# A change to a kernel

A Trainium2 kernel in raw Bass. Each change is traced through the code before it is run; then its result is given, and at the end why.

## The inputs

From the reference program:

~~~python
D_MODEL = 1024
BATCH = 1
SEQ = 512
DEPTH = 2
D_BRANCH = 512
M_HEADS = 4
M_HEAD_DIM = D_BRANCH // M_HEADS
M_CHUNK = 64
M_CONV = 4
R_BLOCKS = 8
R_BLOCK_DIM = D_BRANCH // R_BLOCKS
R_CONV = 4
R_C = 8.0
A_HEADS = 8
A_HEAD_DIM = D_BRANCH // A_HEADS
IDX_HEADS = 8
IDX_DIM = 64
TOPK_MAX = 256
Q_BLOCK = 128
ROPE_THETA = 10000.0
D_FF = 3 * D_MODEL
FFN_CONV = 3
EPS = 1e-6
IN_SPLITS = (
    2 * D_BRANCH,
    D_BRANCH,
    D_BRANCH,
    M_HEADS,
    M_HEADS,
    D_BRANCH,
    D_BRANCH,
    D_BRANCH,
    D_BRANCH,
    D_BRANCH,
    IDX_HEADS * IDX_DIM,
    IDX_DIM,
    IDX_HEADS,
    3 * D_MODEL,
)
N_IN = sum(IN_SPLITS)
CHUNK = 64
D_RWKV = D_MODEL // 2
HEAD_SIZE = 64
N_HEADS = D_RWKV // HEAD_SIZE
D_DECAY_LORA = max(32, int(round(1.8 * D_MODEL ** 0.5 / 32)) * 32)
D_AAA_LORA = max(32, int(round(1.8 * D_MODEL ** 0.5 / 32)) * 32)
D_MV_LORA = max(32, int(round(0.7 * D_MODEL ** 0.5 / 32)) * 32)
D_POOL = D_MODEL // 2
N_MOD = 6 * D_MODEL
def setup_inputs(seed=0):
    out = dict(first_inputs(seed))
    for name, value in second_inputs(seed + 1).items():
        if name != "x":
            out[name + "_2"] = value
    return out
def setup_inputs(seed=0):
    import zlib
    import numpy as np
    out = dict(_drawn_inputs(seed))
    spreads = {}
    factors = {'mlstm_conv_b': 5.5,
     'mlstm_i_bias': 64.0,
     'mlstm_norm': 5.305,
     'rglru_b_a': 44.713,
     'rglru_b_x': 23.775,
     'ffn_conv_b': 3.239,
     'norm_final': 2.729,
     'v_down_2': 2.987,
     'mu_v_2': 7.021,
     'w_up_2': 8.0,
     'a0_2': 8.0,
     'v0_2': 64.0,
     'v_up_2': 2.956,
     'k_k_2': 15.22,
     'k_a_2': 4.192,
     'lnx_g_2': 10.987,
     'lnx_b_2': 60.595,
     'pool_scale_2': 9.388,
     'norm_ffn': 4.118,
     'norm2_g_2': 3.491}
    for name, (base, spread) in spreads.items():
        noise = np.random.default_rng([zlib.crc32(name.encode()), seed]).standard_normal(out[name].shape)
        drawn = base * np.exp(spread * noise) if base else spread * noise
        out[name] = __import__('jax').numpy.asarray(drawn.astype(out[name].dtype))
    for name, factor in factors.items():
        out[name] = (out[name] * factor).astype(out[name].dtype)
    return out
~~~

## The kernel

This version passes the check below. Parts that the changes do not touch are left out, as marked.

~~~python
import math
from collections import namedtuple
from contextlib import ExitStack, contextmanager
import numpy as np
import concourse.bass as bass
from concourse import mybir
FP32 = mybir.dt.float32
FP32R = mybir.dt.float32r
ALU = mybir.AluOpType
ACT = mybir.ActivationFunctionType
AX = mybir.AxisListType
P = 128
D = 1024
S = 512
DEPTH = 2
KD = D // P
ST = S // P
# ... lines 18 to 31 left out
CH = 64
NCH = S // CH
NP = 4
# ... lines 35 to 43 left out
    cols = {}
# ... lines 45 to 71 left out
class Core:
# ... lines 73 to 79 left out
    def sem(self, name):
        if name not in self.sems:
            if name not in self.idle and self.made < self.MOST:
                self.idle[name] = self.ctx.enter_context(self.nc.semaphore(name))
                self.made += 1
            self.sems[name] = self.idle.pop(name if name in self.idle else next(iter(self.idle)))
        if name not in self.used and not name.startswith(self.LASTING):
            self.used.append(name)
        return self.sems[name]
    @contextmanager
    def stage(self):
# ... lines 91 to 93 left out
        first = [n for n in nums if n - 1 not in nums]
        last = [n for n in nums if n + 1 not in nums]
# ... lines 96 to 108 left out
        self.core = core
# ... lines 110 to 177 left out
        after = self.sections[at + len(names):at + len(names) + 1] if more else []
# ... lines 179 to 193 left out
class Kernel:
# ... lines 195 to 204 left out
        self.core = core = Core(nc, ctx)
# ... lines 206 to 210 left out
        self.cols = core.sb("param_cols", [P, 2, P])
        self.small = core.sb("small", [P, 300])
        flat = core.sb("arena", [P, 52 * S + 16])
        self.arena = flat[:, 0:52 * S].rearrange("p (a n) -> p a n", n=S)
# ... lines 215 to 217 left out
        self.pad = [pads[:, 0:S + 16], pads[:, 600:600 + S + 16]]
        self.ps = ctx.enter_context(nc.psum_tensor("banks", [P, 8, S], FP32))
# ... lines 220 to 226 left out
    def c(self, name):
        a, b = CONST_COLS[name]
        return self.const[:, a:b]
    def col(self, name, j=0):
# ... lines 231 to 238 left out
    def params(self, bank=5):
        nc, core, ps = self.nc, self.core, self.ps
# ... lines 241 to 308 left out
        sem = self.core.sem
# ... lines 310 to 337 left out
    def sum_columns(self, pe, n, sq, cols, first, last):
# ... lines 339 to 341 left out
        for t in range(ST):
            ins = self.nc.tensor.matmul(self.ps[:, 4 + t, 0:w], sq[:, t * P:t * P + P], cols,
# ... lines 344 to 347 left out
    def spread_pe(self, pe, n, rstd, bank, wait=True):
        if wait:
            pe.wait_ge(n.rstd, 1)
        for t in range(ST):
            ins = self.nc.tensor.matmul(self.ps[:, bank, t * P:t * P + P], rstd[:, t:t + 1].to_broadcast([P, P]),
                                        self.c("ident"), start=True, stop=True)
        ins.then_inc(n.spread, 1)
# ... lines 355 to 433 left out
    def merge(self, srcs, gate, acc_at, prod_at, out, first_bank=None, last_gates=None):
        nc, core, ring, ps, A = self.nc, self.core, self.ring, self.ps, self.arena
        u = self.u0["branch"]
        sem = core.sem
# ... lines 438 to 444 left out
        def act_part(act):
            for b in range(n_br):
# ... lines 447 to 449 left out
                if b or not first_made:
                    nc.scalar.activation(dst, self.tiles(srcs[b], 4), ACT.Copy).then_inc(y_hi, 1)
# ... lines 452 to 486 left out
        def dve_part(dve):
            def lo_of(b):
                dve.wait_ge(y_hi, b + 1 - first_made)
                hl = slice(4 * (b % 2), 4 * (b % 2) + 4)
                nc.vector.tensor_tensor(self.lo[:, hl, :], self.tiles(srcs[b], 4),
                                        self.hi[:, hl, :].bitcast(FP32), ALU.subtract).then_inc(y_lo, 1)
# ... lines 493 to 526 left out
class Outer:
    def __init__(self, k, tag, name, pairs, source, base=0, gate=None, first=2, cut=False):
        self.cut, self.tag = cut, tag
        self.k, self.pairs, self.source, self.base, self.gate, self.first = k, pairs, source, base, gate, first
# ... lines 531 to 545 left out
    def hi(self, act, i, s):
        self.k.nc.scalar.activation(self.k.hi[:, self.at(i, s), :], self.source(i, s), ACT.Copy).then_inc(self.hi_ok, 1)
    def lo(self, dve, i, s):
        k = self.k
        dve.wait_ge(self.hi_ok, i * 2 + (s + 1))
        k.nc.vector.tensor_tensor(k.lo[:, self.at(i, s), :], self.source(i, s), k.hi[:, self.at(i, s), :].bitcast(FP32),
                                  ALU.subtract).then_inc(self.lo_ok, 1)
    def slot_pe(self, pe, i, s, first):
# ... lines 554 to 559 left out
        for kk in range(width):
            op = self.base + 2 * s + kk
            for m in range(KD):
# ... lines 563 to 565 left out
                ins = three_pass(k.nc, k.ps[:, m, :], (wh[:, kk, cols], wl[:, kk, cols]),
                                 (k.hi[:, op, :], k.lo[:, op, :]), first and kk == 0, False)
                if kk == 0 and m == 0:
                    ins.then_inc(ring.tile[s], 1)
                elif kk == width - 1 and m == KD - 1:
                    ins.then_inc(ring.done[s], 1)
    def last_pe(self, pe, between):
# ... lines 573 to 577 left out
        for n, m in enumerate(self.order):
            cols = slice(m * P, m * P + P)
            for kk in (0, 1):
                op = self.base + 2 * s + kk
                ins = three_pass(k.nc, k.ps[:, m, :], (wh[:, kk, cols], wl[:, kk, cols]),
                                 (k.hi[:, op, :], k.lo[:, op, :]), False, kk == 1)
                if n == 0 and kk == 0:
                    ins.then_inc(ring.tile[s], 1)
                elif n == KD - 1 and kk == 1:
                    ins.then_inc(ring.done[s], 1)
                elif kk == 1:
                    ins.then_inc(self.tile_ok, 1)
            between(n)
    def early(self):
        last = self.pairs - 1
# ... lines 593 to 691 left out
    def norm_twice(self, nxt):
        k, n, last_u = self.k, self.n, self.u0 + self.pairs
        ps, nc = k.ps, k.nc
# ... lines 695 to 735 left out
        def final_x(dve):
            dve.wait_ge(n.spread, 2)
            for m in range(KD):
                g = nxt.col("first_gain", m)
                ins = nc.vector.scalar_tensor_tensor(k.x[:, m, :], k.x[:, m, :], g, ps[:, 5, :], ALU.mult, ALU.mult)
            ins.then_inc(k.core.sem("x_final"), 1)
# ... lines 742 to 744 left out
class First(Kernel):
    AQ, AK, AV, QI, KI, SC, YB, T = 0, 4, 8, 12, 16, 17, 21, 25
# ... lines 747 to 819 left out
    def top_rounds(self, dve, qt, r0, r1):
        A, w, best = self.arena, (qt + 1) * P, self.small[:, 0:8]
        total = A[:, self.SC + qt, 0:w]
        left = A[:, self.SC, 2 * P:2 * P + w] if qt == 1 else A[:, self.AV + 2, 0:w]
# ... lines 824 to 831 left out
    def branch_inputs(self, n, rope_dram, small_dram, before, after=None, raw=None):
        nc, core, ring, ps, A = self.nc, self.core, self.ring, self.ps, self.arena
        u, sem, pad = self.u0, core.sem, self.pad
# ... lines 835 to 853 left out
        LT = [A[:, self.QI + 1 + i, :] for i in range(3)]
# ... lines 855 to 862 left out
        pad_zero, pad_ok, conv_ok, silu_ok = sem("pad_zero"), sem("pad_ok"), sem("conv_ok"), sem("silu_ok")
        bias_in, wax_in, mv_ok, mo_ok, rg_ok = sem("bias_in"), sem("lru_w_in"), sem("mv_ok"), sem("mo_ok"), sem("rg_ok")
        neg_abs, soft, am_rows, am_t, am_ok, enm_ok = (sem("forget_abs"), sem("softplus"), sem("am_rows"),
                                                       sem("am_transposed"), sem("am_ok"), sem("exp_neg_m"))
# ... lines 867 to 1043 left out
        def rope_act(act, i, u_, b):
            self.wait_tile(act, u_, b)
            act.wait_ge(turn_used, i)
            for q in range(4):
                ins = nc.scalar.activation(turned[b % 2][32 * q:32 * q + 32, :],
                                           ps[32 * swapped(q):32 * swapped(q) + 32, b, :], ACT.Copy)
            ins.then_inc(turn_ok, 1)
# ... lines 1051 to 1059 left out
        def pad_act(act, i, u_, b):
# ... lines 1061 to 1063 left out
            nc.scalar.activation(pad[b % 2][:, 3:3 + S], ps[:, b, :], ACT.Copy).then_inc(ring.bank_free[b], 1)
# ... lines 1065 to 1074 left out
        def lru_gates_act(act, j):
# ... lines 1076 to 1080 left out
            for m, name in ((0, "lru_ba"), (1, "lru_bx")):
                for q in (0, 1):
                    r = slice(64 * q, 64 * q + 64)
                    ins = nc.scalar.activation(LT[m][r, :], ps[64 * m:64 * m + 64, 4 + q, :], ACT.Sigmoid,
                                               bias=self.col(name, j)[r, :])
                ins.then_inc(rl_ok, 1)
# ... lines 1087 to 1096 left out
        def act_part(act):
# ... lines 1098 to 1100 left out
            for q in range(4):
                ins = nc.scalar.activation(turned[1][32 * q:32 * q + 32, :],
                                           ps[32 * swapped(q):32 * swapped(q) + 32, 1, :], ACT.Copy)
            ins.then_inc(turn_ok, 1)
# ... lines 1105 to 1147 left out
            for b in range(4):
                self.wait_tile(act, u["mv"], 3)
                nc.scalar.activation(self.values[:, b, :, 0:P], ps[:, b, :].rearrange("p (h d) -> p h d", h=4),
                                     ACT.Copy).then_inc(ring.bank_free[b], 1)
# ... lines 1152 to 1195 left out
            for h in (0, 1):
# ... lines 1197 to 1201 left out
                nc.scalar.activation(A[:, self.YA + h, :], ps[:, turn_bank[h], :], ACT.Copy,
                                     scale=self.col("mlstm_norm", h)).then_inc(yt_used, 1)
            for b in range(4):
                self.wait_tile(act, u["av"], 3)
                nc.scalar.activation(A[:, self.AV + b, :], ps[:, b, :], ACT.Copy).then_inc(ring.bank_free[b], 1)
        tt_, ts_, stt_ = nc.vector.tensor_tensor, nc.vector.tensor_scalar, nc.vector.scalar_tensor_tensor
# ... lines 1208 to 1213 left out
        def forget_dve(dve):
# ... lines 1215 to 1221 left out
            stt_(R2, R0, -1.0, R0, ALU.mult, ALU.max).then_inc(neg_abs, 1)
# ... lines 1223 to 1237 left out
        def index_sum(dve, qt, hs):
            w = (qt + 1) * P
            total = A[:, self.SC + qt, 0:w]
            for h in hs:
# ... lines 1242 to 1246 left out
                else:
                    stt_(total, relu[c % 2][:, 0:w], g, total, ALU.mult, ALU.add).then_inc(relu_used, 1)
# ... lines 1249 to 1253 left out
        def conv_dve(dve, i, b, w, j, dst, taps, jw):
# ... lines 1255 to 1257 left out
            for t in range(1, taps):
                dve.drain()
                ins = stt_(dst, src[:, t:t + S], self.col(w + "_w", jw + t * self.conv_tiles[w]), dst,
                           ALU.mult, ALU.add)
            ins.then_inc(conv_ok, 1)
        def gap_dve(dve, h):
# ... lines 1264 to 1266 left out
            for j in range(ST):
                e = prob[:, off[j]:off[j] + S - j * P]
                ts_(e, ps[:, 7, j * P:S], am[:, j, h:h + 1], 0.0, ALU.subtract, ALU.max).then_inc(gap, 1)
        def prob_dve(dve, h):
            for j in range(ST):
# ... lines 1272 to 1277 left out
                stt_(e, score_at[j], SCALE, e, ALU.mult, ALU.mult).then_inc(p_ok, 1)
        def value_dve(dve, h):
            head = lambda v: v[:, 4 * h:4 * h + 4]
            blocks = lambda v: v.rearrange("p (t d) -> p t d", t=ST)
            wide = lambda v: head(v).unsqueeze(2).to_broadcast([P, ST, P])
# ... lines 1283 to 1294 left out
            tt_(y, value_at[:, :, 0:P], wide(rcp), ALU.mult).then_inc(pv_used, 1)
# ... lines 1296 to 1300 left out
            tt_(y, y, wide(stat), ALU.add).then_inc(cent, 1)
# ... lines 1302 to 1307 left out
        def lambda_dve(dve):
            lam = self.param("lambda")
            stt_(lru_c, lam, -1.0, lam, ALU.mult, ALU.max).then_inc(lam_neg, 1)
# ... lines 1311 to 1336 left out
        def lru_weight(dve, j):
# ... lines 1338 to 1345 left out
            stt_(t, y, 1.0, t, ALU.add, ALU.mult).then_inc(lru_w, 1)
# ... lines 1347 to 1468 left out
    def gates_attention(self):
        nc, core, ring, ps, A = self.nc, self.core, self.ring, self.ps, self.arena
        u = self.u0["gates"]
        sem = core.sem
# ... lines 1473 to 1479 left out
        SC = 64 ** -0.5
# ... lines 1481 to 1568 left out
        def att_act(act, n0):
            qt = order[n0]
            n = (qt + 1) * P
            for h in range(A_HEADS):
# ... lines 1573 to 1579 left out
                nc.scalar.activation(prob_t[c % 2][:, 0:n], ps[:, 5, 0:n], ACT.Copy).then_inc(pt_ok, 1)
# ... lines 1581 to 1619 left out
        def att_dve(dve, n0):
# ... lines 1621 to 1640 left out
            nc.vector.tensor_tensor(A[:, self.SC + qt, :].rearrange("p (h d) -> p h d", h=A_HEADS),
                                    ps[:, 6, :].rearrange("p (h d) -> p h d", h=A_HEADS),
                                    tot.unsqueeze(2).to_broadcast([P, A_HEADS, 64]), ALU.mult).then_inc(y_ok, 1)
# ... lines 1644 to 1674 left out
    def ffn_up(self, n, ada, mod_at, params, down):
# ... lines 1676 to 1682 left out
        nc, core, ring, ps, A = self.nc, self.core, self.ring, self.ps, self.arena
        u = self.u0["up"]
        sem = core.sem
        pad_zero, pad_ok, conv_ok, gelu_ok = sem("up_pad_zero"), sem("up_pad_ok"), sem("up_conv_ok"), sem("gelu_ok")
        spent = sem("act_spent")
        pad = self.pad
# ... lines 1689 to 1691 left out
        LAST = 11
# ... lines 1693 to 1700 left out
                        last = nc.tensor.matmul(ps[32 * r:32 * r + 32, 4, 0:48], self.c("ident2")[:, 32 * g:32 * g + 32],
                                                columns[:, r, :], start=(g == 0), stop=(g == 1))
# ... lines 1703 to 1730 left out
        def dve_part(dve):
# ... lines 1732 to 1734 left out
            def conv(i):
                for t in (0, 1):
# ... lines 1737 to 1741 left out
                    for k in (1, 2):
                        dve.drain()
                        ins = nc.vector.scalar_tensor_tensor(g[t], pad[t][:, 1 + k:1 + k + S], w[k], g[t],
                                                             ALU.mult, ALU.add)
                    ins.then_inc(conv_ok, 1)
            def condition(i):
                dve.wait_ge(ada_in, i * 16 + 16)
                nc.vector.tensor_scalar(acc, ada_w[:, 0, :], c_act[:, 0:1], None, ALU.mult)
                for k in range(1, KD):
                    dve.drain()
                    ins = nc.vector.scalar_tensor_tensor(acc, ada_w[:, k, :], c_act[:, k:k + 1], acc,
                                                         ALU.mult, ALU.add)
                ins.then_inc(ada_used, 1)
# ... lines 1755 to 1772 left out
            condition(LAST).then_inc(mod_sums, 1)
# ... lines 1774 to 1784 left out
        def bank_ready(pe, m):
            if m < 4:
                pe.wait_ge(ring.bank_free[m], u + LAST + 1)
# ... lines 1788 to 1794 left out
        A = self.arena
# ... lines 1796 to 1852 left out
class Second(Kernel):
    R, K, V, B, KK, G, GG, YB = 0, 4, 8, 12, 16, 20, 24, 28
# ... lines 1855 to 1874 left out
    def sections(self, w_in, v_down, proj_a, proj_b, w_out, gu, down):
# ... lines 1876 to 1880 left out
        def columns(v, first, other=SLOT, step=512):
# ... lines 1882 to 1894 left out
        half = lambda b: b[:, 0:1024]
# ... lines 1896 to 1927 left out
    def inputs(self, n, pool_w, lora_w, x_final, final_x=None):
        nc, core, ring, ps, A = self.nc, self.core, self.ring, self.ps, self.arena
        u = self.u0
        sem = core.sem
        pad, pad_zero, pad_ok, shift_ok = self.pad, sem("pad_zero"), sem("pad_ok"), sem("shift_ok")
        poolw_in, pooled_ok, pool_prod, pool_read = sem("pool_w_in"), sem("pooled"), sem("pool_product"), sem("pool_read")
        tmp = [A[:, self.TMP, :], A[:, self.TMP + 1, :]]
        wide = A[:, 42:44, :].rearrange("p a n -> p (a n)")[:, 0:S + 16]
# ... lines 1936 to 1943 left out
        def shift_act(act, n, u_, b):
            self.wait_tile(act, u_, b)
            act.wait_ge(shift_ok, n)
            nc.scalar.activation(pad[b % 2][:, W:W + S], ps[:, b, :], ACT.Copy).then_inc(ring.bank_free[b], 1)
# ... lines 1948 to 1955 left out
        def pool_out(act, g):
            act.wait_ge(pool_prod, g + 1)
            nc.scalar.activation(A[:, self.YB + g, :], ps[:, 4 + g, :], ACT.Copy,
                                 scale=self.col("pool_scale", g)).then_inc(pool_read, 1)
# ... lines 1960 to 2002 left out
        def pool_step(act, g):
# ... lines 2004 to 2007 left out
            nc.scalar.activation(pad[0][:, W:W + S], ps[:, g, :], ACT.Copy).then_inc(ring.bank_free[g], 1)
# ... lines 2009 to 2069 left out
        def dve_part(dve):
# ... lines 2071 to 2077 left out
            for b, name in enumerate(("mu_l0", "mu_l1", "mu_l2")):
                shift_dve(dve, b + 1, b, self.col(name), A[:, self.LORA + b, :])
# ... lines 2080 to 2092 left out
    def prepare(self, v_first):
        nc, core, ring, ps, A = self.nc, self.core, self.ring, self.ps, self.arena
        u = self.u0["gates_b"]
        sem = core.sem
# ... lines 2097 to 2103 left out
        t_ok, t_used = sem("tm_turned"), sem("tm_used")
# ... lines 2105 to 2112 left out
        jobs = [(src, dst, g) for src, dst in ((self.V, self.V_TM), (self.K, self.KB_TM), (self.B, self.BB_TM))
# ... lines 2114 to 2133 left out
        def pe_part(pe):
# ... lines 2135 to 2165 left out
            for n, (src, _, g) in enumerate(jobs):
                if n == 0:
                    pe.wait_ge(gg, 4)
                elif n == 1 and self.l:
                    pe.wait_ge(vv, 4)
                elif n == 2:
                    pe.wait_ge(root, 4)
                elif n == 3:
                    pe.wait_ge(bv_ok, 4)
                elif n == 4:
# ... lines 2176 to 2179 left out
                for cc in (0, 1):
                    for pr in range(NP):
                        for h in (0, 1):
                            q = self.halves(h)
                            col = (cc * NP + pr) * CH
                            tok = (2 * g + cc) * CH
                            last = nc.tensor.matmul(ps[q, turn_bank[n % 4], col:col + CH], A[q, src + pr, tok:tok + CH],
                                                    self.c("ident")[q, q], start=True, stop=True)
                last.then_inc(t_ok, 1)
# ... lines 2189 to 2196 left out
        def act_part(act):
            for j in range(4):
# ... lines 2199 to 2201 left out
                nc.scalar.activation(T[0], ps[:, 4, :], ACT.Sigmoid, bias=self.col("w0", j)).then_inc(dec, 1)
                nc.scalar.activation(A[:, self.B + j, :], ps[:, 5, :], ACT.Sigmoid, bias=self.col("a0", j))\
                    .then_inc(aa, 1)
                if self.l:
                    act.wait_ge(lora_v, j + 1)
                    nc.scalar.activation(T[1], ps[:, 7, :], ACT.Sigmoid, bias=self.col("v0", j)).then_inc(vv, 1)
                nc.scalar.activation(A[:, self.GG + j, :], ps[:, 6, :], ACT.Copy).then_inc(gg, 1)
# ... lines 2209 to 2224 left out
            for n, (_, dst, g) in enumerate(jobs):
                act.wait_ge(t_ok, n + 1)
                nc.scalar.activation(A[:, dst + g, :], ps[:, turn_bank[n % 4], :], ACT.Copy,
# ... lines 2228 to 2230 left out
        def dve_part(dve):
            ts_, tt_, stt_ = nc.vector.tensor_scalar, nc.vector.tensor_tensor, nc.vector.scalar_tensor_tensor
# ... lines 2233 to 2235 left out
            for j in range(4):
                r, kx, v, b, kk, g, vf = (A[:, x + j, :] for x in (self.R, self.K, self.V, self.B, self.KK,
                                                                   self.G, self.VF))
                ts_(kk, kx, self.col("k_k", j), None, ALU.mult)
# ... lines 2240 to 2245 left out
                if self.l:
                    tt_(X0, vf, v, ALU.subtract)
# ... lines 2248 to 2254 left out
                ts_(X0, b, 1.0, self.col("k_a", j), ALU.subtract, ALU.mult)
                dve.drain()
                stt_(kx, X0, 1.0, kx, ALU.add, ALU.mult)
                dve.drain()
                stt_(T[3], r, self.col("r_k", j), kx, ALU.mult, ALU.mult).then_inc(rk_ok, 1)
# ... lines 2260 to 2274 left out
                k3, e3 = (y.rearrange("p (c t) -> p c t", t=CH) for y in (kk, T[0]))
                tt_(k3[:, :, 1:CH], k3[:, :, 1:CH], e3[:, :, 0:CH - 1], ALU.mult)
                tt_(kx, kx, T[1], ALU.mult)
                tt_(b, b, T[1], ALU.mult)
                nc.vector.tensor_copy(egl[:, 8 * j:8 * j + 8].unsqueeze(2), e3[:, :, CH - 1:CH])
                dve.drain().then_inc(used, 1)
                if j < 3:
                    i, s = ((1, 0), (2, 0), (2, 1))[j]
                    self.schedule.lo(dve, u + i, s)
            for s in (0, 1):
                self.schedule.lo(dve, u + 3, s)
        return Parts(sp_part, pe_part, act_part, dve_part)
    def halves(self, h):
        return slice(64 * h, 64 * h + 64)
    def scan(self):
        nc, core, ps, A = self.nc, self.core, self.ps, self.arena
# ... lines 2291 to 2308 stand in the diff
                                                            sem("scan_y_read"))
        wide = lambda m: m.unsqueeze(1).to_broadcast([P, 8, CH])
        as3 = lambda v: v.rearrange("p (u n) -> p u n", n=CH)
        LEVELS = (2, 4, 8, 16, 32)
        cols = lambda cc, pr: slice((cc * NP + pr) * CH, (cc * NP + pr) * CH + CH)
        quarter = lambda pr: slice(pr * CH, pr * CH + CH)
# ... lines 2315 to 2338 stand in the diff
                for h in (0, 1):
                    q, other, col = self.halves(h), self.halves(1 - h), cols(cc, pr)
                    nc.tensor.matmul(ps[other, S_BANK, quarter(pr)], A[q, self.KK + pr, tok],
                                     state[cc][q, quarter(pr)], start=True, stop=False)
                    last = nc.tensor.matmul(ps[other, S_BANK, quarter(pr)], AKT[q, col], A[q, self.V_TM + g, col],
                                            start=False, stop=True)
                return last
            def solve(g, cc):
                pe.wait_ge(r_ok, 2 * g + cc + 1)
                pe.wait_ge(final, 2 * g + cc + 1)
                for pr in range(NP):
                    for h in (0, 1):
                        other = self.halves(1 - h)
                        last = nc.tensor.matmul(ps[self.halves(h), S_BANK, upper(pr)],
                                                inverse[other, cc * 256 + pr * CH:cc * 256 + pr * CH + CH],
                                                rhs[other, quarter(pr)], start=True, stop=True)
                last.then_inc(u_ps, 1)
            def update(g, cc, pr):
                for h in (0, 1):
                    q, col = self.halves(h), cols(cc, pr)
                    nc.tensor.matmul(ps[q, S_BANK, quarter(pr)], A[q, self.KB_TM + g, col], A[q, self.V_TM + g, col],
                                     start=True, stop=False)
                    last = nc.tensor.matmul(ps[q, S_BANK, quarter(pr)], A[q, self.BB_TM + g, col],
                                            U[cc][q, quarter(pr)], start=False, stop=True)
                return last
            def w_product(cc, pr):
                for h in (0, 1):
                    q, other = self.halves(h), self.halves(1 - h)
                    last = nc.tensor.matmul(ps[other, w_bank[cc], quarter(pr)], AT[q, cols(cc, pr)],
                                            XX[cc][q, upper(pr)], start=True, stop=True)
                return last
# ... lines 2370 to 2378 stand in the diff
                            if n < LAST:
                                nc.tensor.matmul(ps[q, x_bank[cc], quarter(pr)], XX[cc][other, quarter(pr)],
                                                 W[other, col], start=True, stop=True)
                                last = nc.tensor.matmul(ps[other, xt_bank[cc], quarter(pr)], W[other, col],
                                                        XX[cc][other, quarter(pr)], start=True, stop=True)
                            else:
# ... lines 2385 to 2420 stand in the diff
                        pe.wait_ge(x_ok, 10 * k + 2 * n + cc + 1)
                        if g >= 0 and cc == 0:
                            if n == 1:
                                pe.wait_ge(u_ok, 2 * g + 1)
# ... lines 2425 to 2432 stand in the diff
                            last = w_product(cc, pr)
                            if g >= 0:
                                if n == 1 and pr % 2:
# ... lines 2436 to 2443 stand in the diff
                    if g >= 0:
                        if n == 1 or n == 4:
                            s.then_inc(s_ps, 1)
                        elif n == 2:
                            y.then_inc(y_ps, 1)
                            pe.wait_ge(s_ok, 2 * g + 2)
                            for pr in range(NP):
# ... lines 2451 to 2476 stand in the diff
                last = update(3, 0, pr)
# ... lines 2478 to 2483 stand in the diff
            pe.wait_ge(s_ok, 8)
            for pr in range(NP):
                last = right_side(3, 1, pr)
            last.then_inc(r_ps, 1)
            solve(3, 1)
            pe.wait_ge(u_ok, 8)
            pe.wait_ge(y_used, 7)
            for pr in range(NP):
                last = output(3, 1, pr)
            last.then_inc(y_ps, 1)
# ... lines 2494 to 2500 stand in the diff
                                     ACT.Copy).then_inc(y_used, 1)
            def keep_right(c):
                act.wait_ge(r_ps, c + 1)
                nc.scalar.activation(rhs, ps[:, S_BANK, 0:256], ACT.Copy).then_inc(r_ok, 1)
# ... lines 2505 to 2512 stand in the diff
                keep_output(g, 0)
                keep_right(2 * g + 1)
# ... lines 2515 to 2546 stand in the diff
                tt_(new, old, ps[:, S_BANK, 0:256], ALU.add)
                dve.drain()
# ... lines 2549 to 2580 stand in the diff
                            tt_(xx, xx, x_pair[cc], ALU.subtract)
                            dve.drain().then_inc(x_ok, 1)
                        else:
# ... lines 2584 to 2591 stand in the diff
    def mixed(self):
        nc, core, ring, ps, A = self.nc, self.core, self.ring, self.ps, self.arena
        u = self.u0["gates_a"] + 1
        sem = core.sem
        cent, sq_ok, var_ok, root, y_ok, yt, y_out = (sem("centred"), sem("sq_tm"), sem("var"), sem("std"),
                                                      sem("y_tm"), sem("y_t"), sem("y_affine"))
        spent, half_hi, half_lo, pool_in = sem("gate_spent"), sem("branch_half_hi"), sem("branch_half_lo"), sem("pool_in")
        y = self.tiles(self.KB_TM, 4).rearrange("p g (u n) -> p (g u) n", n=CH)
        sq = self.tiles(self.V_TM, 4).rearrange("p g (u n) -> p (g u) n", n=CH)
        stat = self.small[:, 32:64]
        wide = lambda v: v.unsqueeze(2).to_broadcast([P, 32, CH])
        y_read, keys_read = sem("scan_y_read"), sem("rhs_ps")
        def sp_part(sp):
            sp.wait_ge(keys_read, NCH)
            sp.wait_ge(sem("pool_kept"), 16)
            sp.dma_start(self.tiles(self.KK, 4), self.kept_pool).then_inc(pool_in, 16)
        def pe_part(pe):
# ... lines 2609 to 2611 left out
            for pr in range(NP):
                for c in range(NCH):
                    for h in (0, 1):
                        q = self.halves(h)
                        col = ((c % 2) * NP + pr) * CH
                        last = nc.tensor.matmul(ps[q, 4 + pr, c * CH:c * CH + CH],
                                                A[q, self.KB_TM + c // 2, col:col + CH],
# ... lines 2619 to 2623 left out
        def act_part(act):
# ... lines 2625 to 2633 left out
            for s in (0, 1):
                act.wait_ge(spent, s + 1)
                nc.scalar.activation(self.hi[:, 2 * s:2 * s + 2, :], self.tiles(self.KK + 2 * s, 2), ACT.Copy)\
# ... lines 2637 to 2639 left out
            for pr in range(NP):
                act.wait_ge(yt, pr + 1)
                nc.scalar.activation(A[:, self.R + pr, :], ps[:, 4 + pr, :], ACT.Identity,
                                     scale=self.col("lnx_g", pr), bias=self.col("lnx_b", pr)).then_inc(y_out, 1)
            act.wait_ge(sem("y_gated"), 1)
        def dve_part(dve):
# ... lines 2646 to 2649 left out
            ts_(stat, stat, -1.0 / CH, None, ALU.mult)
            dve.drain()
            tt_(y, y, wide(stat), ALU.add).then_inc(cent, 1)
# ... lines 2653 to 2655 left out
            ts_(stat, stat, 1.0 / CH, EPS_GN, ALU.mult, ALU.add).then_inc(var_ok, 1)
# ... lines 2657 to 2659 left out
            tt_(y, y, wide(stat), ALU.mult).then_inc(y_ok, 1)
            self.schedule.lo(dve, u + 1, 0)
            for s in (0, 1):
                dve.wait_ge(half_hi, s + 1)
                nc.vector.tensor_tensor(self.lo[:, 2 * s:2 * s + 2, :], self.tiles(self.KK + 2 * s, 2),
                                        self.hi[:, 2 * s:2 * s + 2, :].bitcast(FP32), ALU.subtract).then_inc(half_lo, 1)
            self.schedule.lo(dve, u + 1, 1)
            for pr in range(NP):
                dst = A[:, self.R + pr, :]
# ... lines 2669 to 2674 left out
    def gate_up(self, n, params, down):
        nc, core, ring, ps, A = self.nc, self.core, self.ring, self.ps, self.arena
# ... lines 2677 to 2679 left out
        LAST = 10
        def pe_part(pe):
            self.pe_first(pe, u, n)
            with pe.Fori(1, LAST) as i:
                self.pe_feature(pe, i + u)
            self.pe_feature(pe, u + LAST, spent, (lambda: params.pe(pe)) if params else None)
        def act_part(act):
# ... lines 2687 to 2692 left out
            with act.Fori(0, LAST) as i:
                turn(i)
                self.schedule.hi(act, i + (u + 1), 1)
            turn(LAST)
# ... lines 2697 to 2699 left out
            self.schedule.hi(act, u + LAST + 1, 1)
        def dve_part(dve):
# ... lines 2702 to 2709 left out
            with dve.Fori(0, LAST) as i:
# ... lines 2711 to 2714 left out
            self.schedule.lo(dve, u + LAST + 1, 0)
            if params:
                params.dve(dve)
            product(LAST, 0)
            for s in (0, 1):
                down.lo(dve, 0, s)
            product(LAST, 1)
            self.schedule.lo(dve, u + LAST + 1, 1)
        def bank_ready(pe, m):
            if m < 4:
                pe.wait_ge(ring.bank_free[m], u + LAST + 1)
            elif m == 5 and params:
# ... lines 2727 to 2729 left out
    def output(self, down, out):
        nc, core, ps, A = self.nc, self.core, self.ps, self.arena
        sem = core.sem
# ... lines 2733 to 2774 left out
        def act_part(act):
            down.act(act)
            for m in range(KD):
# ... lines 2778 to 2781 left out
                nc.scalar.activation(self.x[:, m, :], self.x[:, m, :], ACT.Copy, scale=self.col("gain", m))\
# ... lines 2783 to 2786 left out
            for t in range(ST):
                nc.scalar.activation(y[:, t, 0:512], ps[:, t, :], ACT.Copy, scale=rstd[:, t:t + 1])\
# ... lines 2789 to 2833 left out
        after = self.down.early() if nxt else self.output(self.down, out_dram)
# ... lines 2835 to 2951 left out
        core = f[0].core
# ... lines 2953 to 2962 left out
def opening(k, x_dram, pos_dram, c_dram, const_dram, rope_scratch, small_dram):
    nc, core, ps, A = k.nc, k.core, k.ps, k.arena
# ... lines 2965 to 3001 left out
    def raw_act(act, tiles, banks):
        for m, b in zip(tiles, banks):
            act.wait_ge(raw_t, m + 1)
            nc.scalar.activation(k.x[:, m, :], ps[:, b, :], ACT.Copy).then_inc(n.x, 1)
# ... lines 3006 to 3068 left out
    def dve_part(dve):
        ts_, tt_, stt_ = nc.vector.tensor_scalar, nc.vector.tensor_tensor, nc.vector.scalar_tensor_tensor
# ... lines 3071 to 3111 left out
        for m in range(KD):
            dve.wait_ge(n.hi, m + 1)
            stt_(k.lo[:, m, :], ps[:, bank_of[m], :], k.col("norm_mix", m), k.hi[:, m, :].bitcast(FP32),
                 ALU.mult, ALU.subtract).then_inc(n.lo, 1)
# ... lines 3116 to 3144 left out
~~~

## The check

Each version is built for the chip and then run in the instruction-level simulator with its race detector on. The run must end, and the outputs must be finite and agree with the reference within bounds. A version can fail by a data race, a semaphore race, a deadlock, NaN or inf, wrong values, a read of memory that it has not written, or a refusal by the build. The simulator fills memory that was never written with NaN and refuses most reads of bytes that still belong to an earlier tile.

## Change 1, to the kernel above

~~~diff
--- before.py
+++ after.py
@@ -2291,18 +2291,19 @@
         sem = core.sem
         AT, W = A[:, 48, :], A[:, 49, :]
         XX = [A[:, 50 + cc, :] for cc in (0, 1)]
-        AKT, PKT, PBT = (A[:, 8 + j, :] for j in range(3))
+        AKT, PKT = (A[:, 8 + j, :] for j in range(2))
+        PBT = (A[:, 10, :], A[:, 23, :])
         state, U = ([A[:, t, i * 256:i * 256 + 256] for i in (0, 1)] for t in (11, 20))
-        rhs, inverse, first = A[:, 21, 0:256], A[:, 22, :], A[:, 23, :]
-        started = (A[:, 23:51:27, 0:256], A[:, 23:52:28, 0:256])
+        rhs, inverse = A[:, 21, 0:256], A[:, 22, :]
+        first = (A[:, 23, :], A[:, 23, :], AKT, AKT)
         w_bank = (6, 7)
         xt_bank, x_bank = (0, 2), (1, 3)
         x_pair = (ps[:, 0:2, 0:256], ps[:, 2:4, 0:256])
         S_BANK, Y_BANK = 4, 5
         egl = self.small[:, 0:32].rearrange("p (j c) -> p j c", c=NCH)
         start_ps, a_ok, final = sem("products"), sem("factor_ok"), sem("inverse_ok")
-        ak_ps, ak_ok, pk_ps, pk_ok, pb_ps, pb_ok = (sem("ak_ps"), sem("ak_ok"), sem("pk_ps"), sem("pk_ok"),
-                                                    sem("pb_ps"), sem("pb_ok"))
+        outer_ps, ak_ok, pk_ok, pb_ok = sem("outer_products"), sem("ak_ok"), sem("pk_ok"), sem("pb_ok")
+        t_ok, xt_ok = sem("start_ok"), sem("start_turned")
         w_ps, w_ok, x_ps, x_ok = sem("w_ps"), sem("w_ok"), sem("x_ps"), sem("x_ok")
         r_ps, r_ok, u_ps, u_ok, y_ps, s_ps, s_ok, y_used = (sem("rhs_ps"), sem("rhs_ok"), sem("u_ps"), sem("u_ok"),
                                                             sem("scan_y"), sem("state_ps"), sem("state_ok"),
@@ -2315,24 +2316,31 @@
         upper = lambda pr: slice(256 + pr * CH, 256 + pr * CH + CH)
         LAST = len(LEVELS) - 1
         def pe_part(pe):
-            def key_product(g, cc, pr, bank, left, right, across=False):
+            def key_products(g, cc, pr, bank, left):
                 tok = slice((2 * g + cc) * CH, (2 * g + cc) * CH + CH)
                 for h in (0, 1):
                     q = self.halves(h)
-                    out = self.halves(1 - h) if across else q
-                    last = nc.tensor.matmul(ps[out, bank, cols(cc, pr)], A[q, left + pr, tok], A[q, right + pr, tok],
+                    out = ps[q, bank + cc, :].rearrange("p (a n) -> p a n", a=2)[:, :, quarter(pr)]
+                    last = nc.tensor.matmul(out, A[q, left + pr, tok], A[q, self.R + pr:self.KK + pr + 1:self.KK, tok],
                                             start=True, stop=True)
                 return last
-            def start_product(g, cc, pr):
-                key_product(g, cc, pr, 0, self.B, self.KK)
-                return key_product(g, cc, pr, 1, self.B, self.KK, across=True)
+            def start_products(g):
+                for cc in (0, 1):
+                    for pr in range(NP):
+                        last = key_products(g, cc, pr, 0, self.B)
+                last.then_inc(start_ps, 1)
+            def outer_products(g):
+                for cc in (0, 1):
+                    for pr in range(NP):
+                        last = key_products(g, cc, pr, 2, self.K)
+                last.then_inc(outer_ps, 1)
             def output(g, cc, pr):
                 tok = slice((2 * g + cc) * CH, (2 * g + cc) * CH + CH)
                 for h in (0, 1):
                     q, col, o = self.halves(h), cols(cc, pr), quarter(pr)
                     nc.tensor.matmul(ps[q, Y_BANK, o], A[q, self.R + pr, tok], state[cc][q, o], start=True, stop=False)
                     nc.tensor.matmul(ps[q, Y_BANK, o], PKT[q, col], A[q, self.V_TM + g, col], start=False, stop=False)
-                    last = nc.tensor.matmul(ps[q, Y_BANK, o], PBT[q, col], U[cc][q, o], start=False, stop=True)
+                    last = nc.tensor.matmul(ps[q, Y_BANK, o], PBT[g % 2][q, col], U[cc][q, o], start=False, stop=True)
                 return last
             def right_side(g, cc, pr):
                 tok = slice((2 * g + cc) * CH, (2 * g + cc) * CH + CH)
@@ -2370,9 +2378,13 @@
             def x_products(k, n):
                 for cc in (0, 1):
                     pe.wait_ge(w_ok, 10 * k + 2 * n + cc + 1)
-                    if n == 0 and cc:
-                        pe.wait_ge(pb_ok, max(k, 1))
-                        pe.wait_ge(ak_ok, 1)
+                    if n == 0:
+                        pe.wait_ge(xt_ok, 2 * k + cc + 1)
+                        if cc == 0:
+                            pe.wait_ge(pb_ok, k + 1)
+                        else:
+                            pe.wait_ge(ak_ok, max(k, 1))
+                            pe.wait_ge(pk_ok, max(k, 1))
                     for pr in range(NP):
                         for h in (0, 1):
                             q, other, col = self.halves(h), self.halves(1 - h), cols(cc, pr)
@@ -2385,36 +2397,21 @@
                                 last = nc.tensor.matmul(ps[other, w_bank[cc], upper(pr)], W[other, col],
                                                         XX[cc][other, quarter(pr)], start=True, stop=True)
                     last.then_inc(x_ps, 1)
-            def right_and_outer(g):
+            def first_right(g):
                 pe.wait_ge(ak_ok, g + 1)
                 pe.wait_ge(s_ok, 2 * g + 1)
-                if g:
-                    pe.wait_ge(y_used, 2 * g)
                 for pr in range(NP):
                     last = right_side(g, 0, pr)
-                    for cc in (0, 1):
-                        outer = key_product(g, cc, pr, Y_BANK, self.K, self.R)
                 last.then_inc(r_ps, 1)
-                outer.then_inc(pk_ps, 1)
             for b in range(4):
                 pe.wait_ge(self.ring.bank_free[b], self.u0["gates_a"] + 1)
-            for cc in (0, 1):
-                for pr in range(NP):
-                    last = start_product(0, cc, pr)
-            last.then_inc(start_ps, 1)
-            for cc in (0, 1):
-                for pr in range(NP):
-                    last = key_product(0, cc, pr, 2, self.K, self.KK)
-            last.then_inc(ak_ps, 1)
-            for cc in (0, 1):
-                for pr in range(NP):
-                    last = key_product(0, cc, pr, 3, self.B, self.R)
-            last.then_inc(pb_ps, 1)
+            start_products(0)
+            outer_products(0)
             pe.wait_ge(sem("tm_used"), 12)
             for g in range(-1, 3):
                 k = g + 1
                 if g >= 0:
-                    right_and_outer(g)
+                    first_right(g)
                 pe.wait_ge(a_ok, k + 1)
                 for n in range(LAST + 1):
                     for cc in (0, 1):
@@ -2425,8 +2422,8 @@
                             elif n == 2:
                                 pe.wait_ge(pk_ok, g + 1)
                                 pe.wait_ge(pb_ok, g + 1)
-                            elif n == 3:
-                                pe.wait_ge(y_used, 2 * g + 1)
+                                if g:
+                                    pe.wait_ge(y_used, 2 * g)
                             elif n == 4:
                                 pe.wait_ge(u_ok, 2 * g + 2)
                         for pr in range(NP):
@@ -2436,8 +2433,6 @@
                                     s = update(g, 0, 2 * cc + pr // 2)
                                 elif n == 2 and pr % 2:
                                     y = output(g, 0, 2 * cc + pr // 2)
-                                elif n == 3:
-                                    ak = key_product(k, cc, pr, Y_BANK, self.K, self.KK)
                                 elif n == 4 and pr % 2:
                                     s = update(g, 1, 2 * cc + pr // 2)
                         last.then_inc(w_ps, 1)
@@ -2451,26 +2446,19 @@
                                 last = right_side(g, 1, pr)
                             last.then_inc(r_ps, 1)
                         elif n == 3:
-                            ak.then_inc(ak_ps, 1)
                             solve(g, 1)
                     if n == LAST and k < 3:
-                        for cc in (0, 1):
-                            for pr in range(NP):
-                                last = start_product(k + 1, cc, pr)
-                        last.then_inc(start_ps, 1)
+                        start_products(k + 1)
                     x_products(k, n)
                     if g >= 0 and n == 0:
                         solve(g, 0)
                 if g >= 0:
-                    pe.wait_ge(ak_ok, k + 1)
+                    pe.wait_ge(y_used, 2 * g + 1)
                     for pr in range(NP):
                         last = output(g, 1, pr)
                     last.then_inc(y_ps, 1)
-                    for cc in (0, 1):
-                        for pr in range(NP):
-                            last = key_product(k, cc, pr, 3, self.B, self.R)
-                    last.then_inc(pb_ps, 1)
-            right_and_outer(3)
+                    outer_products(k)
+            first_right(3)
             solve(3, 0)
             pe.wait_ge(u_ok, 7)
             for pr in range(NP):
@@ -2478,6 +2466,7 @@
             last.then_inc(s_ps, 1)
             pe.wait_ge(pk_ok, 4)
             pe.wait_ge(pb_ok, 4)
+            pe.wait_ge(y_used, 6)
             for pr in range(NP):
                 last = output(3, 0, pr)
             last.then_inc(y_ps, 1)
@@ -2494,7 +2483,16 @@
         def act_part(act):
             def factor(g):
                 act.wait_ge(start_ps, g + 1)
-                nc.scalar.activation(AT, ps[:, 0, :], ACT.Copy).then_inc(a_ok, 1)
+                nc.scalar.activation(AT.rearrange("p (b n) -> p b n", b=2), ps[:, 0:2, 256:512], ACT.Copy).then_inc(a_ok, 1)
+            def cross_start(g):
+                act.wait_ge(t_ok, g + 1)
+                for cc in (0, 1):
+                    if g:
+                        act.wait_ge(final, 2 * g - 1 + cc)
+                    for h in (0, 1):
+                        ins = nc.scalar.activation(XX[cc][self.halves(1 - h), 0:256],
+                                                   first[g][self.halves(h), cc * 256:cc * 256 + 256], ACT.Copy)
+                    ins.then_inc(xt_ok, 1)
             def keep_output(g, cc):
                 act.wait_ge(y_ps, 2 * g + cc + 1)
                 nc.scalar.activation(A[:, self.KB_TM + g, cc * 256:cc * 256 + 256], ps[:, Y_BANK, 0:256],
@@ -2505,8 +2503,9 @@
             def keep_solution(c):
                 act.wait_ge(u_ps, c + 1)
                 nc.scalar.activation(U[c % 2], ps[:, S_BANK, 256:512], ACT.Copy).then_inc(u_ok, 1)
-            factor(0)
-            factor(1)
+            for g in (0, 1):
+                factor(g)
+                cross_start(g)
             for g in range(4):
                 keep_right(2 * g)
                 keep_solution(2 * g)
@@ -2515,32 +2514,36 @@
                 keep_solution(2 * g + 1)
                 if g < 2:
                     factor(g + 2)
+                    cross_start(g + 2)
                 keep_output(g, 1)
         def dve_part(dve):
             tt_, stt_ = nc.vector.tensor_tensor, nc.vector.scalar_tensor_tensor
             half = lambda v, cc: v.rearrange("p (c n) -> p c n", c=2)[:, cc, :]
             both = lambda v: v.rearrange("p b (u n) -> p b u n", n=CH)
+            halves = lambda v: v.rearrange("p (b n) -> p b n", b=2)
             four = lambda m: m.unsqueeze(1).unsqueeze(1).to_broadcast([P, 2, NP, CH])
-            first_halves = first.rearrange("p (b n) -> p b n", b=2)
-            def first_level(g, cc):
+            def first_level(g):
                 dve.wait_ge(a_ok, g + 1)
-                tt_(both(first_halves), both(ps[:, 0:2, cc * 256:cc * 256 + 256]), four(self.c("levelT1")), ALU.mult)
-            def first_inverse(cc):
+                if g:
+                    dve.wait_ge(xt_ok, 2 * g)
+                tt_(as3(first[g]), both(ps[:, 0:2, 256:512]), four(self.c("levelT1")), ALU.mult)
                 dve.drain()
-                tt_(both(started[cc]), four(self.c("ident2")), both(first_halves), ALU.subtract)
-                dve.drain()
-                nc.vector.transpose(XX[cc][:, 256:512], half(first, 0))
+                tt_(as3(first[g]), wide(self.c("ident2")), as3(first[g]), ALU.subtract)
+                dve.drain().then_inc(t_ok, 1)
+            def first_inverse(g, cc):
+                nc.vector.transpose(XX[cc][:, 256:512], half(first[g], cc))
                 dve.drain().then_inc(x_ok, 1)
-            def key_mask(g, bank):
-                dve.wait_ge(ak_ps, g + 1)
-                tt_(as3(AKT), as3(ps[:, bank, :]), wide(self.c("upper")), ALU.mult).then_inc(ak_ok, 1)
+            def key_mask(g):
+                dve.wait_ge(outer_ps, g + 1)
+                tt_(both(halves(AKT)), both(ps[:, 2:4, 256:512]), four(self.c("upper")), ALU.mult).then_inc(ak_ok, 1)
             def output_mask(g):
-                dve.wait_ge(pk_ps, g + 1)
-                tt_(as3(PKT), as3(ps[:, Y_BANK, :]), wide(self.c("upper_eq")), ALU.mult).then_inc(pk_ok, 1)
+                tt_(both(halves(PKT)), both(ps[:, 2:4, 0:256]), four(self.c("upper_eq")), ALU.mult).then_inc(pk_ok, 1)
             def solution_mask(g):
-                dve.wait_ge(pb_ps, g + 1)
-                stt_(as3(PBT), as3(ps[:, 3, :]), -1.0, wide(self.c("upper_eq")), ALU.mult, ALU.mult)\
-                    .then_inc(pb_ok, 1)
+                dve.wait_ge(start_ps, g + 1)
+                for cc in (0, 1):
+                    last = stt_(as3(half(PBT[g % 2], cc)), as3(ps[:, cc, 0:256]), -1.0,
+                                self.c("upper_eq").unsqueeze(1).to_broadcast([P, NP, CH]), ALU.mult, ALU.mult)
+                last.then_inc(pb_ok, 1)
             def next_state(c):
                 old, new = state[c % 2], state[1 - c % 2]
                 dve.wait_ge(s_ps, c + 1)
@@ -2549,32 +2552,36 @@
                 tt_(as3(new), as3(new), egl[:, :, c:c + 1].to_broadcast([P, NP, CH]), ALU.mult).then_inc(s_ok, 1)
             dve.wait_ge(sem("tm_turned"), 12)
             nc.vector.memset(state[0], 0.0).then_inc(s_ok, 1)
+            first_level(0)
             for cc in (0, 1):
-                first_level(0, cc)
-                first_inverse(cc)
-            key_mask(0, 2)
+                first_inverse(0, cc)
+            key_mask(0)
+            output_mask(0)
             solution_mask(0)
             for g in range(-1, 3):
                 k = g + 1
-                if k > 1:
-                    solution_mask(g)
+                if g > 0:
+                    dve.wait_ge(xt_ok, 2 * k + 2)
+                    key_mask(g)
+                if g >= 0:
+                    if g == 0:
+                        dve.wait_ge(xt_ok, 2 * k + 2)
+                    solution_mask(k)
                 for n, lv in enumerate(LEVELS):
                     level = self.c(f"level{lv}").unsqueeze(1).to_broadcast([P, NP, CH])
                     for cc in (0, 1):
                         dve.wait_ge(w_ps, 10 * k + 2 * n + cc + 1)
                         tt_(as3(half(W, cc)), as3(ps[:, w_bank[cc], 0:256]), level, ALU.mult).then_inc(w_ok, 1)
                     if g >= 0:
-                        if n == 0:
+                        if n == 0 and g:
                             output_mask(g)
                         elif n == 1:
                             next_state(2 * g)
-                        elif n == 3:
-                            key_mask(k, Y_BANK)
                         elif n == 4:
                             next_state(2 * g + 1)
+                    if n == LAST and k < 3:
+                        first_level(k + 1)
                     for cc in (0, 1):
-                        if n == LAST and k < 3:
-                            first_level(k + 1, cc)
                         dve.wait_ge(x_ps, 10 * k + 2 * n + cc + 1)
                         if n < LAST:
                             xx = XX[cc].rearrange("p (b n) -> p b n", b=2)
@@ -2584,8 +2591,8 @@
                             tt_(half(inverse, cc), XX[cc][:, 0:256], ps[:, w_bank[cc], 256:512], ALU.subtract)\
                                 .then_inc(final, 1)
                             if k < 3:
-                                first_inverse(cc)
-            solution_mask(3)
+                                first_inverse(k + 1, cc)
+            key_mask(3)
             output_mask(3)
             next_state(6)
         return Parts(None, pe_part, act_part, dve_part)
~~~

### Trace

1. Hunks in order.
- Names: `PBT` becomes tiles (10, 23); `first` becomes tiles (23, 23, AKT, AKT); `started` goes; `ak_ps`, `pk_ps`, `pb_ps` give way to `outer_ps`; `t_ok`, `xt_ok` are new.
- `key_products`: one matmul, moving operand two tiles, output bank `bank+cc` columns pr·64 and 256+pr·64; `start_products` banks 0, 1; `outer_products` banks 2, 3.
- `output` reads `PBT[g % 2]`.
- `x_products` n=0: new waits on `xt_ok`, `pb_ok`, `ak_ok`, `pk_ok`.
- `first_right` drops `y_used` and the Y_BANK products.
- `y_used` waits move to n==2, before `output(g,1)` and before `output(3,0)`.
- ACT: `factor` reads `ps[:, 0:2, 256:512]`; new `cross_start`.
- DVE: `first_level`, `first_inverse` and the three masks are rewritten and reordered.

2. The moving operand. `self.R + pr:self.KK + pr + 1:self.KK` with R=0, KK=16 gives tiles pr and 16+pr, shape [64, 2, 64]; the output is [64, 2, 64] in one bank, 128 columns. Columns 0:256 hold left·R, 256:512 hold left·KK. So AT and AKT come from 256:512, PBT and PKT from 0:256, bank = cc, which matches `cols(cc, pr)`. Every matmul has `start=True, stop=True`, so cleared written-bits lose no sum.

3. Do row tiles collide? The Trainium skill, "PSUM — Partial Sum Buffer", requires two row tiles not to write one bank at once, and reports the error for one bank × quadrant. h=0 writes partitions 0:64 and h=1 writes 64:128, disjoint quadrants, and the next pr returns to the same row tile and quadrants.

4. Shapes in `first_level`. `tt_(as3(first[g]), both(ps[:, 0:2, 256:512]), four(...))`: output [128, 8, 64], inputs [128, 2, 4, 64]. Both count 512 elements in the same order. Whether the builder accepts unequal ranks is not shown, and the Trainium skill does not say. This remains a possible refusal.

5. `cross_start` reads partitions `halves(h)` and writes `halves(1-h)` on ACT, SBUF to SBUF. The printed kernel already shifts partitions on ACT in `rope_act`, there from PSUM; 64-partition starts at 0 and 64 are quadrant aligned, and no bias pointer is involved. The crossed copy of I − B·KK·levelT1 reproduces the old `across=True` half, provided `ident2` and `levelT1` repeat over both partition halves, as their use over 128 partitions in the old `first_level` and `first_inverse` implied.

6. Opening, deadlock test. PE: `start_products(0)` (start_ps=1), `outer_products(0)` (outer_ps=1). ACT `factor(0)` gives a_ok=1. DVE `first_level(0)` gives t_ok=1, `first_inverse` x_ok=1, 2, then ak_ok=1, pk_ok=1, pb_ok=1. ACT `cross_start(0)` gives xt_ok=2. PE k=0 n=0 needs xt_ok 1, pb_ok 1, then xt_ok 2, ak_ok 1, pk_ok 1: all reachable.

7. PSUM bank conflicts in the opening. ACT `factor(0)` reads banks 0, 1. `solution_mask(0)` reads them too, waiting only `start_ps`, but DVE already passed `a_ok >= 1` in `first_level(0)`. PE writes banks 0, 1 in `x_products(0,0)` after pb_ok 1, banks 2, 3 after ak_ok 1 and pk_ok 1. Closed.

8. Later starts. `start_products(k+1)` at n=LAST follows `pe.wait_ge(x_ok, 10k+8+cc+1)` for both cc, which covers DVE's reads of `x_pair` at n=3. `factor(k+1)` overwrites AT after start_ps, which comes from a later matmul; the Trainium skill, "TensorE: Matmul & The Clock Gate", states matmuls complete in program order, so the level-4 `w_product` reads are done. `cross_start(g)` waits `final >= 2g-1+cc`, the DVE op reading `XX[cc][:, 0:256]`, itself after `x_ps` of the last PE read. Closed.

9. Tile 23, shared by `first[0]`, `first[1]`, `PBT[1]`. `first_level(1)` waits `xt_ok >= 2`. `solution_mask(1)` at g=0 waits `xt_ok >= 4`, after `cross_start(1)`; DVE's own transposes end in drains. `solution_mask(3)` at g=2 overwrites PBT[1], last read by `output(1,1)` at the end of g=1. Before it DVE runs `key_mask(2)`, waiting `outer_ps >= 3`, incremented by `outer_products(2)`, issued after `output(1,1)`. Ordered.

10. PBT[0]. `solution_mask(2)` at g=1 follows `key_mask(1)` waiting `outer_ps >= 2`, after `output(0,1)`. Readers: `output(g,0)` waits pb_ok g+1; pb_ok counts one per mask. `solution_mask(k)` reads banks 0, 1 before PE's `x_products(k,0)` wait `pb_ok >= k+1`; PE's start_ps k+1 came one iteration earlier, so no cycle.

11. AKT as `first[2]`. `first_level(2)` runs at k=1 (g=0), n=4, after the wait `w_ps >= 20`, which follows `right_side(0,1)` at n=2, the last reader of AKT for g=0. `key_mask(1)` at g=1 waits `xt_ok >= 6`, after `cross_start(2)`. `first_right(1)` waits ak_ok 2. The same holds for `first[3]` at k=2 with `xt_ok >= 8`. The final `key_mask(3)` waits `outer_ps >= 4`, after `right_side(2,1)`.

12. Cycle test, g=1. DVE waits xt_ok 6. ACT `cross_start(2)` needs t_ok 3 and final 3, 4, all produced in DVE's k=1 pass; ACT's earlier `keep_solution(1)` needs `solve(0,1)` at n=3. `first_level(2)` needs a_ok 3 from `factor(2)`, after start_ps 3, which PE issues before `x_products(1,4)`. ACT then runs `keep_output(0,1)`. No cycle.

13. Banks 2, 3 in the loop. `outer_products(k)` at the end of iteration g writes them; n=4 x products use `w_bank`, and DVE's n=3 reads are covered by x_ok. It produces group k, read by `key_mask(k)` in the next iteration. In iteration g, `x_products(g+1,0)` cc=1 waits ak_ok and pk_ok ≥ g+1. `output_mask(g)` sits after the n=0 W ops, needing only w_ps, and after `key_mask(g)`'s wait. It overwrites PKT, last read by `output(g-1,1)`, before outer_ps. For g=0 both masks came from the opening. cc=0 writes only banks 0, 1. Closed.

14. Y_BANK. `output(g,0)` waits `y_used >= 2g` (at cc=0, n=2), `output(g,1)` waits 2g+1, `output(3,0)` waits 6, `output(3,1)` waits 7. Each covers the previous `keep_output`. The dropped `ak_ok` wait guarded Y_BANK, no longer used for keys.

15. S_BANK in `first_right(g)`: `s_ok >= 2g+1` still covers `next_state(2g-1)`; its waits on that bank did not change.

16. DVE neighbours. `first_inverse` reads `first[g]` after `drain().then_inc(t_ok)`. It overwrites `XX[cc][:, 256:512]` right after the `final` op without the old drains; that op reads columns 0:256, disjoint, and PE's reads of the upper half precede `x_ps`. `first_level` at n=LAST reads banks 0, 1 after a_ok, with no PE writer until pb_ok.

17. Weighing. No race, cycle or layout error follows from the printed lines. The open risk is the rank mismatch in step 4, which rests on unseen builder behaviour. The riskiest access is `first_level` writing AKT, closed by the `w_ps` wait, with `dve.wait_ge(xt_ok, 2 * k + 2)` guarding the rewrite. The forecast is a pass.

Verdict before the run: it passes the check (chance of passing: 62 in 100).

### Result

The version passed the check. It also gave the right result on a Trainium2 chip.

## Why change 1 passed

A near version failed with a data race:

~~~text
RaceCondition: Single-core race (core 0)
WRITE(arena) without proper synchronization with prior op READ(arena) which is Activation instruction #999, but this WRITE is only synchronized with Activation instructions through #998.
Prior Instruction I-17526 : ACT Activation wait:S[conv_ok]>=1 out=[dt.float32@arena_set+1730560:[[26640, 64], [1, 256]]] in=[dt.float32@arena_set+10752:[[26640, 64], [1, 256]], 0, 1, 0] func=ActivationFunctionType.Copy 
Current Instruction I-17532 : ACT Activation wait:S[am_ok]>=1 out=[dt.float32@arena_set+10752:[[26640, 128], [1, 256]]] in=[dt.float32@banks_set+2048:[[4096, 128], [1, 256]], 0, 1, 0] func=ActivationFunctionType.Copy  update:S[exp_neg_m]++1
~~~

From that version to this one (the hunks that bear on the fault; 2 others are left out):

~~~diff
--- before.py
+++ after.py
@@ -2295,5 +2295,6 @@
         PBT = (A[:, 10, :], A[:, 23, :])
         state, U = ([A[:, t, i * 256:i * 256 + 256] for i in (0, 1)] for t in (11, 20))
-        rhs, inverse, first = A[:, 21, 0:256], A[:, 22, :], self.pad[0][:, 0:512]
+        rhs, inverse = A[:, 21, 0:256], A[:, 22, :]
+        first = (A[:, 23, :], A[:, 23, :], AKT, AKT)
         w_bank = (6, 7)
         xt_bank, x_bank = (0, 2), (1, 3)
@@ -2491,5 +2492,5 @@
                     for h in (0, 1):
                         ins = nc.scalar.activation(XX[cc][self.halves(1 - h), 0:256],
-                                                   first[self.halves(h), cc * 256:cc * 256 + 256], ACT.Copy)
+                                                   first[g][self.halves(h), cc * 256:cc * 256 + 256], ACT.Copy)
                     ins.then_inc(xt_ok, 1)
             def keep_output(g, cc):
@@ -2526,10 +2527,10 @@
                 if g:
                     dve.wait_ge(xt_ok, 2 * g)
-                tt_(as3(first), both(ps[:, 0:2, 256:512]), four(self.c("levelT1")), ALU.mult)
+                tt_(as3(first[g]), both(ps[:, 0:2, 256:512]), four(self.c("levelT1")), ALU.mult)
                 dve.drain()
-                tt_(as3(first), wide(self.c("ident2")), as3(first), ALU.subtract)
+                tt_(as3(first[g]), wide(self.c("ident2")), as3(first[g]), ALU.subtract)
                 dve.drain().then_inc(t_ok, 1)
-            def first_inverse(cc):
-                nc.vector.transpose(XX[cc][:, 256:512], half(first, cc))
+            def first_inverse(g, cc):
+                nc.vector.transpose(XX[cc][:, 256:512], half(first[g], cc))
                 dve.drain().then_inc(x_ok, 1)
             def key_mask(g):
@@ -2561,6 +2562,9 @@
                 k = g + 1
                 if g > 0:
+                    dve.wait_ge(xt_ok, 2 * k + 2)
                     key_mask(g)
                 if g >= 0:
+                    if g == 0:
+                        dve.wait_ge(xt_ok, 2 * k + 2)
                     solution_mask(k)
                 for n, lv in enumerate(LEVELS):
~~~

The tightest place is `first`, the scratch that DVE fills and `cross_start` copies on ACT.

In the near version it was `self.pad[0][:, 0:512]`. The message puts that read at arena offset 10752 = 21·512, which is tile 21, the home of `rhs = A[:, 21, 0:256]`. The definition of `pads` is not printed. I-17526 writes 1730560 = 64·26640 + 50·512, which is `XX[0]` from partition 64, so it is the h=0, cc=0 copy, likely of `cross_start(1)`. I-17532 copies bank 4 (2048 = 4·512) into tile 21 after a wait for 1, which is `keep_right(0)` with `r_ps >= 1`.

The rule comes from the message: between two ACT instructions such as these, a write must be synchronized with an earlier read, even on the same engine. Whether this same-engine write-after-read harms a chip was not tested. In the passing kernel `first` was tile 23, clear of `rhs`.

This version uses `first = (A[:, 23, :], A[:, 23, :], AKT, AKT)`, tiles 23 and 8. Those tiles are reused, so each rewrite must follow the last read, by ACT or by PE:
- `dve.wait_ge(xt_ok, 2 * k + 2)` is 4 before `solution_mask(1)`, and 6 and 8 before `key_mask(1)` and `key_mask(2)`.
- `first_level(2)` writes AKT after `w_ps >= 20`, which follows `right_side(0, 1)`, and `first_level(3)` likewise after `w_ps >= 30`.

This version without these waits is not run.

The trace in hindsight. Steps 9 and 11 decided it: they ordered every reuse of tile 23 and AKT after the reads by ACT and PE through `xt_ok` 2, 4, 6, 8, `w_ps` 20 and 30, and `outer_ps` 3, 4.

Step 4 rested on unseen builder behaviour; the pass settles that the [128, 8, 64] output with [128, 2, 4, 64] inputs builds. Step 5 guessed the layout of `ident2` and `levelT1`, which is not printed, and argued the ACT partition shift from `rope_act`; the correct values settle both. Step 3's doubt about row tiles sharing a bank is eased by the chip result.

To carry over. When a change places scratch in a buffer that already has another name, resolve it to its arena offset, list every other writer of those bytes, and find the semaphore wait or the explicit drain that orders each write after the last read, same-engine pairs included.
